# A change to a kernel

A Trainium2 kernel in Tile. Each change is traced through the code before it is run; then its result is given, and at the end why.

## The inputs

From the reference program:

~~~python
D_MODEL = 1024
BATCH = 1
SEQ = 512
DEPTH = 2
GRID_W = 64
CTX_LEN = 256
D_FF = ((8 * D_MODEL // 3 + 255) // 256) * 256
HALF_STEP = 0.5
N_MOD = 9
RMS_EPS = 1e-6
NEG_INF = -1e30
CONV_CH = D_MODEL // 4
CONV_K = 3
POOL_CH = D_MODEL // 4
POOL_WINDOWS = (2, 4, 8, 16)
POOL_GROUP = POOL_CH // 4
NA_HEAD_DIM = 64
NA_CH = D_MODEL // 2
NA_HEADS = NA_CH // NA_HEAD_DIM
NA_KH_MAX = 8
NA_KW = 16
NA_QC = 16
NA_KB = NA_QC + NA_KW - 1
D_MIX = CONV_CH + POOL_CH + NA_CH
OFF_B = CONV_CH
OFF_C = 2 * CONV_CH
OFF_P = 3 * CONV_CH
OFF_Q = 3 * CONV_CH + POOL_CH
OFF_K = OFF_Q + NA_CH
OFF_V = OFF_K + NA_CH
D_IN = OFF_V + NA_CH
kernel_name = 'hybrid_conv_pool_neighbourhood_macaron_dit'
_drawn_inputs = setup_inputs
def setup_inputs(seed: int = 0) -> dict:
    key = jax.random.key(seed)
    ks = jax.random.split(key, 16)
    f32 = jnp.float32
    nrm = lambda k, shape, s: jax.random.normal(k, shape, f32) * s
    return {
        'x': nrm(ks[0], (BATCH, SEQ, D_MODEL), 1.0),
        'c': nrm(ks[1], (BATCH, D_MODEL), 1.0),
        'ctx': nrm(ks[2], (BATCH, CTX_LEN, D_MODEL), 1.0),
        'c_ctx': nrm(ks[3], (D_MODEL,), 1.0),
        'w_mod': nrm(ks[4], (DEPTH, D_MODEL, N_MOD * D_MODEL), 0.5 * D_MODEL ** -0.5),
        'b_mod': nrm(ks[5], (DEPTH, N_MOD * D_MODEL), 0.01),
        'norm_g': 1.0 + nrm(ks[6], (DEPTH, 3, D_MODEL), 0.02),
        'ffn_w_in': nrm(ks[7], (DEPTH, 2, D_MODEL, 2 * D_FF), D_MODEL ** -0.5),
        'ffn_w_out': nrm(ks[8], (DEPTH, 2, D_FF, D_MODEL), D_FF ** -0.5),
        'w_in': nrm(ks[9], (DEPTH, D_MODEL, D_IN), D_MODEL ** -0.5),
        'conv_w': nrm(ks[10], (DEPTH, CONV_K, CONV_CH), CONV_K ** -0.5),
        'pool_w': nrm(ks[11], (DEPTH, len(POOL_WINDOWS), POOL_GROUP, POOL_GROUP), POOL_GROUP ** -0.5),
        'pool_scale': 1.0 + nrm(ks[12], (DEPTH, POOL_CH), 0.1),
        'rpb': nrm(ks[13], (DEPTH, NA_HEADS, 2 * NA_KH_MAX - 1, 2 * NA_KW - 1), 0.1),
        'w_out': nrm(ks[14], (DEPTH, D_MIX, D_MODEL), D_MIX ** -0.5),
        'final_g': 1.0 + nrm(ks[15], (D_MODEL,), 0.02),
    }
def setup_inputs(seed=0):
    import zlib
    import numpy as np
    out = dict(_drawn_inputs(seed))
    spreads = {}
    factors = {'b_mod': 3.664, 'norm_g': 4.777, 'pool_scale': 10.053, 'rpb': 55.624, 'final_g': 8.216}
    for name, (base, spread) in spreads.items():
        noise = np.random.default_rng([zlib.crc32(name.encode()), seed]).standard_normal(out[name].shape)
        drawn = base * np.exp(spread * noise) if base else spread * noise
        out[name] = __import__('jax').numpy.asarray(drawn.astype(out[name].dtype))
    for name, factor in factors.items():
        out[name] = (out[name] * factor).astype(out[name].dtype)
    return out
~~~

## The kernel

This version passes the check below. Parts that the changes do not touch are left out, as marked.

~~~python
import heapq
import numpy as np
import concourse.bass as bass
from concourse import mybir
F32 = mybir.dt.float32
F32R = mybir.dt.float32r
AF = mybir.ActivationFunctionType
OP = mybir.AluOpType
AX = mybir.AxisListType
PSUM = bass.MemoryType.PSUM
DRAM = bass.MemoryType.DRAM
P = 128
D = 1024
KT = 8
NX = 512
NCTX = 256
T = NX + NCTX
NF = 22
DEPTH = 2
EPS = 1e-6
CHUNKS = [[0, 1]] + [list(range(2 + 4 * i, 6 + 4 * i)) for i in range(5)]
UNIT = 1024
FFN_UNITS = 66
MIX_UNITS = 20
LAYER_UNITS = 2 * FFN_UNITS + MIX_UNITS + 8
MIX_TILES = [None, 8, 12, 4, 0, 9, 13, 2, 6, None, 10, 14, 5, 1, 11, 15, 3, 7]
X, C = (0, 512, 0), (512, 256, 1)
XA, XB = (0, 256, 0), (256, 256, 0)
C_C, C_B, C_G, C_FG, C_CW, C_PS, C_PW = 0, 16, 160, 208, 216, 228, 232
NPAR = 232 + 512
K_ID, K_MASK, K_INV, K_EDGE = 0, 128, 224, 226
NCONST = 226 + 32
def flat(ap):
    return ap.rearrange("p a c -> p (a c)")
class Builder:
    NSTG, NHL, NG, NWM = 4, 6, 6, 3
    def __init__(self, tc, nc, ins, out):
        self.tc, self.nc, self.ins, self.out = tc, nc, ins, out
        self.cnt = 0
        self.t = self.base = 0.0
        self.events = []
        self.busy = False
        self.ready = set()
        self.sqs = {}
        self.sq_rest = None
        self.mod_done = set()
    def nm(self, s):
        self.cnt += 1
        return f"{s}_{self.cnt}"
    def bank(self):
        return self.psum.tile([P, 512], F32, tag="b", name=self.nm("b"))
    def tmp(self):
        return self.work.tile([P, 512], F32, tag="tmp", name=self.nm("tmp"))
    def small(self, n):
        return self.pers.tile([P, n], F32, tag="small", bufs=16, name=self.nm("sm"))
    def mixt(self, shape, tag, bufs, dt=F32):
        return self.mix.tile(shape, dt, tag=tag, bufs=bufs, name=self.nm(tag))
    def defer(self, us, fn, tag=None):
        self.cnt += 1
        heapq.heappush(self.events, (max(self.t, self.base) + us, self.cnt, tag, fn))
    def take(self, e):
        self.busy, busy = True, self.busy
        self.base, base = e[0], self.base
        e[3]()
        self.base, self.busy = base, busy
    def adv(self, cols):
        self.t += cols / 2400.0
        while not self.busy and self.events and self.events[0][0] <= self.t:
            self.take(heapq.heappop(self.events))
    def flush(self, until, *tags):
        while not until():
            e = min(x for x in self.events if x[2] in tags)
            self.events.remove(e)
            heapq.heapify(self.events)
            self.take(e)
    def flush_tag(self, tag, *more):
        self.flush(lambda: all(e[2] != tag for e in self.events), tag, *more)
    def flush_all(self):
        while self.events:
            self.take(heapq.heappop(self.events))
    def init_stream(self):
        order = []
        for l in range(DEPTH):
            b = l * LAYER_UNITS
            order += range(b, b + FFN_UNITS + MIX_UNITS)
            wo = list(range(b + FFN_UNITS + MIX_UNITS, b + FFN_UNITS + MIX_UNITS + 8))
            order += wo + wo
            order += range(b + FFN_UNITS + MIX_UNITS + 8, b + LAYER_UNITS)
        self.order = order
        self.w_dma = self.w_split = self.w_used = self.w_base = 0
        self.w_limit = 4
        self.stg, self.hl, self.w_low = {}, {}, {}
    def w_load(self, upto):
        while self.w_dma < min(upto, len(self.order)):
            t = self.pers.tile([P, UNIT], F32, tag="stg", bufs=self.NSTG, name=self.nm("stg"))
            self.nc.sync.dma_start(t, self.ins["w"][self.order[self.w_dma]])
            self.stg[self.w_dma] = t
            self.w_dma += 1
    def w_prep(self, upto):
        while self.w_split < min(upto, self.w_limit, len(self.order)):
            u = self.w_split
            self.w_load(u + 1)
            t = self.pers.tile([P, 2, 8, P], F32R, tag="hl", bufs=self.NHL, name=self.nm("hl"))
            self.nc.scalar.copy(flat(t[:, 0]), self.stg[u])
            self.hl[u] = self.w_low[u] = t
            self.w_split += 1
            self.defer(1.2, lambda u=u: self.w_rest(u), "low")
    def w_rest(self, u):
        if u in self.w_low:
            t = self.w_low.pop(u)
            self.nc.vector.tensor_tensor(flat(t[:, 1]), self.stg.pop(u), flat(t[:, 0]).bitcast(F32), OP.subtract)
            self.defer(1.0, lambda: self.w_load(u + 1 + self.NSTG), "load")
    def w_next(self, more=False):
        if not more:
            self.w_base = self.w_used
        u = self.w_used
        self.w_prep(max(self.w_base + self.NHL - 1, u + 1))
        for i in sorted(self.w_low):
            if i <= u:
                self.w_rest(i)
        self.w_used += 1
        return self.hl.pop(u)
    def w_free(self):
        self.w_base += 1
        self.w_prep(self.w_base + self.NHL - 1)
    def mm(self, w, b, xs, first, last):
        mm = self.nc.tensor.matmul
        whi, wlo = w[:, 0, b, :], w[:, 1, b, :]
        for o, hi, lo in xs:
            mm(o, whi, hi, start=first, stop=False)
            mm(o, whi, lo, start=False, stop=False)
        for o, hi, lo in xs:
            mm(o, wlo, hi, start=False, stop=last)
        self.adv(3 * sum(x[1].shape[-1] for x in xs))
    def mm3(self, o, a, b, first=True, last=True):
        mm = self.nc.tensor.matmul
        mm(o, a[0], b[0], start=first, stop=False)
        mm(o, a[0], b[1], start=False, stop=False)
        mm(o, a[1], b[0], start=False, stop=last)
        n = 1
        for d in b[0].shape[1:]:
            n *= d
        self.adv(3 * n)
    def transposes(self, ps, srcs):
        for i, a in enumerate(srcs):
            self.nc.tensor.transpose(ps[:, i * P:(i + 1) * P], a, self.ident)
        self.adv(260 * len(srcs))
    def split(self, hi, lo, src, wait=1.0, tag="split", after=None):
        self.nc.scalar.copy(hi, src)
        def low():
            self.nc.vector.tensor_tensor(lo, src, hi.bitcast(F32), OP.subtract)
            if after is not None:
                after()
        self.defer(wait, low, tag)
    def mod_put(self, l, c0, n, v, src):
        nc = self.nc
        dst = self.M[l][:, v, c0:c0 + n]
        b = C_B + l * 72 + c0
        slot = c0 // 8
        nc.vector.tensor_tensor(dst, src, self.par[:, b:b + n], OP.add)
        if slot % 3 == 1:
            g = C_G + (l * 3 + slot // 3) * 8 + c0 % 8
            nc.vector.scalar_tensor_tensor(out=dst, in0=dst, scalar=1.0, in1=self.par[:, g:g + n], op0=OP.add, op1=OP.mult)
        elif slot in (2, 8):
            nc.vector.tensor_scalar(dst, dst, 0.5, None, OP.mult)
        self.mod_done.add((l, c0))
    def mod_add(self, acc, k, src):
        for v in range(2):
            sc = self.sc[:, 2 * k + v: 2 * k + v + 1]
            if k == 0:
                self.nc.vector.tensor_scalar(acc[:, v], src, sc, None, OP.mult)
            else:
                self.nc.vector.scalar_tensor_tensor(out=acc[:, v], in0=src, scalar=sc, in1=acc[:, v], op0=OP.mult, op1=OP.add)
    def mod_fold(self, l, c0, n, acc):
        for v in range(2):
            ps = self.bank()
            self.transposes(ps, [acc[:, v, b * P:(b + 1) * P] for b in range(n)])
            r = self.small(4)[:, :n]
            self.nc.vector.tensor_reduce(r, ps[:, :n * P].rearrange("p (b c) -> p b c", b=n), axis=AX.X, op=OP.add)
            self.mod_put(l, c0, n, v, r)
    def mod_acc(self, n):
        return self.wm_pool.tile([P, 2, n * P], F32, tag="acc", bufs=1, name=self.nm("acc"))
    def mod_load(self, l, cb, kh):
        t = self.wm_pool.tile([P, 4, 512], F32, tag="wm", bufs=self.NWM, name=self.nm("wm"))
        self.nc.sync.dma_start(t, self.ins["wm"][l, cb, kh])
        return t
    def mod_chain(self, blocks, first=0, wait=8.0):
# ... lines 188 to 190 left out
        def block(i, w):
# ... lines 192 to 195 left out
            def add(k):
                self.mod_add(acc, k, w[k // 4][:, k % 4, :])
                if k == 4 and more:
                    nxt[0] = self.mod_load(*blocks[i + 1], 0)
            def fold():
                self.mod_fold(l, cb * 4, 4, acc)
                if more:
                    nxt[1] = self.mod_load(*blocks[i + 1], 1)
                    w2 = dict(nxt)
                    self.defer(1.0, lambda: block(i + 1, w2), "mod")
            for k in range(KT):
                self.defer(k * step, lambda k=k: add(k), "mod")
            self.defer(KT * step + 3.0, fold, "mod")
        w = {kh: self.mod_load(*blocks[0], kh) for kh in range(2)}
        self.defer(wait, lambda: block(0, w), "mod")
    def mcol(self, l, v, slot, k):
        self.flush(lambda: any((l, slot * 8 + k - j) in self.mod_done for j in range(k % 4 + 1)), "mod")
        return self.M[l][:, v, slot * 8 + k: slot * 8 + k + 1]
    def sq_add(self, st, k):
# ... lines 215 to 217 left out
        if k == 0:
            a = self.sqs[st] = self.work.tile([P, 512], F32, tag="sqs", bufs=2, name=self.nm("sqs"))
            nc.scalar.activation(a[:, :n], xs, AF.Square)
            return
        a = self.sqs[st]
        sq = self.tmp()
        nc.scalar.activation(sq[:, :n], xs, AF.Square)
        self.sq_flush()
        self.sq_rest = lambda: nc.vector.tensor_tensor(a[:, :n], a[:, :n], sq[:, :n], OP.add)
    def sq_flush(self):
        if self.sq_rest is not None:
            self.sq_rest()
            self.sq_rest = None
    def rstd(self, st):
        nc = self.nc
        nb = st[1] // P
        self.sq_flush()
        a = self.sqs.pop(st)
        ps = self.bank()
        self.transposes(ps, [a[:, b * P:(b + 1) * P] for b in range(nb)])
# ... lines 238 to 247 left out
    def spread(self, st, r):
        bc = self.bank()
        self.transposes(bc, [r[:, b:b + 1].broadcast_to([P, P]) for b in range(st[1] // P)])
        return bc
    def norm_tile(self, l, i, st, bc, k):
        nc = self.nc
        c0, n, v = st
        a, sh = self.mcol(l, v, 3 * i + 1, k), self.mcol(l, v, 3 * i, k)
        t, hf = self.tmp()[:, :n], self.tmp()[:, :n]
        hi, lo = self.hhi[k][:, c0:c0 + n], self.hlo[k][:, c0:c0 + n]
        nc.vector.tensor_tensor(t, self.x[k][:, c0:c0 + n], bc[:, :n], OP.mult)
        nc.scalar.activation(hi, t, AF.Identity, bias=sh, scale=a)
        nc.gpsimd.tensor_scalar(hf, t, a, sh, OP.mult, OP.add)
        def rest():
            nc.vector.tensor_tensor(lo, hf, hi.bitcast(F32), OP.subtract)
            self.ready.add((st, k))
        return rest
    def with_rstd(self, st, then, wait):
        tag = ("norm", st)
        def first():
            r = self.rstd(st)
            self.defer(2.3, lambda: then(self.spread(st, r)), tag)
        self.defer(wait, first, tag)
    def norm(self, l, i, st, wait):
        self.ready -= {(st, k) for k in range(KT)}
        tag = ("norm", st)
        def tiles(bc, k, rest):
            more = self.norm_tile(l, i, st, bc, k) if k < KT else None
            if rest is not None:
                rest()
            if k < KT:
                self.defer(1.3 * st[1] / 512 if k else 0.0, lambda: tiles(bc, k + 1, more), tag)
        self.with_rstd(st, lambda bc: tiles(bc, 0, None), wait)
    def h(self, st, k):
        self.flush(lambda: (st, k) in self.ready, ("norm", st))
        c = slice(st[0], st[0] + st[1])
        return self.hhi[k][:, c], self.hlo[k][:, c]
    def gemm_group(self, st, tiles, ks, wof, src):
        ps = {t: self.bank()[:, :st[1]] for t in tiles}
        for ki, k in enumerate(ks):
            hi, lo = src(k)
            for t in tiles:
                w, b = wof(t, k)
                self.mm(w, b, [(ps[t], hi, lo)], ki == 0, ki == len(ks) - 1)
        return ps
    def gemm_last(self, l, slot, streams, ks, wget, src, then, skip=0, free=0):
        for si, st in enumerate(streams):
            for gr in ((0, 1, 2, 3), (4,), (5,), (6,), (7,)) if si == 0 else ((n,) for n in range(8)):
                if si == 0 and gr[0] < skip:
                    continue
                ps = self.gemm_group(st, gr, ks, wget(gr), lambda k: src(st, k))
                for n in gr:
                    self.x_update(l, slot, st, n, ps[n])
                    self.sq_add(st, n)
                if free and si == len(streams) - 1 and gr[-1] % free == free - 1:
                    self.w_free()
            then(st, self.W1 if si == 0 else self.W2)
    def x_update(self, l, slot, st, n, ps):
        c0, w, v = st
        xs = self.x[n][:, c0:c0 + w]
        self.nc.vector.scalar_tensor_tensor(out=xs, in0=ps, scalar=self.mcol(l, v, slot, n), in1=xs, op0=OP.mult, op1=OP.add)
    def gate(self, f, a_ps, b_ps, c0, n):
        nc = self.nc
        s = self.tmp()[:, :n]
        g = self.g[f]
        hi, lo = g[:, 0, c0:c0 + n], g[:, 1, c0:c0 + n]
        nc.scalar.activation(s, a_ps, AF.Silu)
        def prod():
            nc.vector.tensor_tensor(s, s, b_ps, OP.mult)
            self.defer(0.7, high, "gate")
        def high():
            nc.scalar.copy(hi, s)
            self.defer(0.7, low, "gate")
        def low():
            nc.vector.tensor_tensor(lo, s, hi.bitcast(F32), OP.subtract)
            self.g_cols[f] += n
        self.defer(0.6, prod, "gate")
    def joined(self, streams):
        return (X, C if C in streams else None)
    def ffn_in(self, f, streams):
        wa, wb = self.w_next(), self.w_next(True)
        _, part = self.joined(streams)
        bx = [self.bank() for _ in range(2)]
        bc = self.bank() if part else None
        for w, wt in enumerate((wa, wb)):
            for k in range(KT):
                xs = [(bx[w], self.hhi[k][:, :512], self.hlo[k][:, :512])]
                if part:
                    xs.append((bc[:, w * 256:(w + 1) * 256], self.hhi[k][:, 512:], self.hlo[k][:, 512:]))
                self.mm(wt, k, xs, k == 0, k == KT - 1)
        self.gate(f, bx[0], bx[1], 0, 512)
        if part:
            self.gate(f, bc[:, :256], bc[:, 256:], 512, 256)
    def ffn_in_first(self, fs, streams):
        ws = {}
        for f in fs:
            for w in (0, 1):
                ws[(f, w)] = self.w_next(len(ws) > 0)
        for st in streams:
            ps = self.gemm_group(st, list(ws), range(KT), lambda t, k: (ws[t], k), lambda k: self.h(st, k))
            for f in fs:
                self.gate(f, ps[(f, 0)], ps[(f, 1)], st[0], st[1])
    def ffn_out(self, l, slot, fs, streams, then=None):
# ... lines 351 to 353 left out
        def wof(n, f):
            if n // npu == len(ws):
                ws.append(self.w_next(then is not None and len(ws) > 0))
            return ws[n // npu], (n % npu) * len(fs) + fs.index(f)
        def src(st, f):
            self.flush(lambda: self.g_cols[f] == total, "gate")
            c = slice(st[0], st[0] + st[1])
            return self.g[f][:, 0, c], self.g[f][:, 1, c]
        if then is not None:
            self.gemm_last(l, slot, streams, fs, lambda gr: wof, src, then, free=npu)
            return
        full, part = self.joined(streams)
        for n in range(8):
            bx = self.bank()
            if part and n % 2 == 0:
                bc = self.bank()
            for fi, f in enumerate(fs):
                w, b = wof(n, f)
                xs = [(bx, *src(full, f))]
                if part:
                    xs.append((bc[:, n % 2 * 256:n % 2 * 256 + 256], *src(part, f)))
                self.mm(w, b, xs, fi == 0, fi == len(fs) - 1)
            self.x_update(l, slot, full, n, bx)
# ... lines 377 to 379 left out
    def ffn(self, l, s, streams, mods, then, start=None):
        slot = 2 if s == 0 else 8
        self.g, self.g_cols = {}, dict.fromkeys(range(NF), 0)
        name = f"{l}{s}"
        with self.tc.tile_pool(name="wm" + name, bufs=1, reuse_waits="tile") as self.wm_pool, \
                self.tc.tile_pool(name="g" + name, bufs=1, reuse_waits="tile") as self.gpool:
            if start is not None:
                start()
            else:
                self.mod_chain(mods)
            pending = None
            for ci, fs in enumerate(CHUNKS):
                for f in fs:
                    self.g[f] = self.gpool.tile([P, 2, T], F32R, tag="g", bufs=self.NG, name=self.nm("g"))
                if ci == 0:
                    self.ffn_in_first(fs, streams)
                else:
                    for i, f in enumerate(fs):
                        self.ffn_in(f, streams)
                        if i == (1 if start is not None and ci == 1 else 0):
                            self.ffn_out(l, slot, pending, streams)
                pending = fs
            self.flush_tag("mod")
            self.ffn_out(l, slot, pending, streams, then)
    def project(self, w, streams, step=None):
        pieces = [(st, self.bank()[:, :st[1]]) for st in streams]
        for k in range(KT):
            self.mm(w, k, [(ps, *self.h(st, k)) for st, ps in pieces], k == 0, k == KT - 1)
            if step is not None:
                step(k)
        return pieces
    def values(self, half, w, tiles):
        nc = self.nc
        st = X if tiles[0] < 4 else C
        bs = [self.bank()[:, :256] for _ in tiles]
        for k in range(KT):
            self.h(st, k)
            wt = w[k // 4]
            ws = [flat(wt[:, i])[:, k % 4 * 256:k % 4 * 256 + 256] for i in range(2)]
            for t, o in zip(tiles, bs):
                c = slice(t * P, t * P + P)
                self.mm3(o, (self.hhi[k][:, c], self.hlo[k][:, c]), ws, k == 0, k == KT - 1)
        for b in range(0, len(tiles), 2):
            sb = self.tmp()
            for i in range(2):
                nc.scalar.copy(sb[:, i * 256:(i + 1) * 256], bs[b + i])
            rows = self.vd[tiles[b] * P:(tiles[b] + 2) * P, half * 256:(half + 1) * 256]
            nc.scalar.dma_start(rows.rearrange("(t p) n -> p t n", p=P), sb.rearrange("p (t n) -> p t n", t=2))
    def values_load(self, g):
        nc = self.nc
        vf = self.mixt([P, 10, P], "vf", 1)
        cols = slice(g * P, (g + 1) * P)
        rc = self.vd[0:512, cols].rearrange("(r c) n -> r c n", c=64)
        def load():
            for j in range(4):
                c = (0, 8, 24, 32)[j]
                for rg in range(2):
                    nc.scalar.dma_start(vf[:, 2 * j + rg, :], rc[4 * rg:4 * rg + 4, c:c + 32, :])
            nc.scalar.dma_start(vf[:, 8:10, :], self.vd[512:768, cols].rearrange("(t p) n -> p t n", p=P))
        self.defer(4.0 if g % 2 == 0 else 0.0, load, "attend")
        return vf
    def tables(self, l, g):
        es = []
        src = self.rpbd[l]
        for h in range(2):
            e = self.mixt([P, 512], "E", 2)
            ap = bass.AP(tensor=src.tensor, offset=src.offset + (2 * g + h) * 24 * 1024 + 7 * 64 + 15,
                         ap=[[1024 - 64, 8], [1024 - 1, 16], [1, 496]])
            self.nc.sync.dma_start(e[:, :496], ap)
            es.append(e.rearrange("p (r c) -> p r c", r=8))
        return es
    def qk(self, which, w, streams, dst):
        sc = 0.125 if which == "q" else 1.0
        for st, ps in self.project(w, streams):
            c = slice(st[0], st[0] + st[1])
            hi, lo = dst[0][:, c], dst[1][:, c]
            if which == "q":
                q = self.tmp()[:, :st[1]]
                if st is X:
                    self.nc.scalar.activation(q.rearrange("p (j r c) -> p r j c", j=4, r=8), ps.rearrange("p (r j c) -> p r j c", r=8, j=4),
                                              AF.Copy, scale=sc)
                else:
                    self.nc.scalar.activation(q, ps, AF.Copy, scale=sc)
                ps = q
            self.split(hi, lo, ps, tag="qk")
    def attend(self, l, g, kinds, step, vf, E):
        nc = self.nc
        q, k = self.q, self.k
        items = [(kind, h) for kind in kinds for h in range(2)]
        st, pts = {}, {}
        vhl = []
        def load_v():
            vhl.append(self.mixt([P, 2, 10, P], "vhl", 1, F32R))
            self.split(vhl[0][:, 0], vhl[0][:, 1], vf, 1.5, "attend")
        def scores(i):
            kind, h = items[i]
            r = slice(64 * h, 64 * h + 64)
            s = self.bank()
            if kind < 4:
                b0 = (0, 8, 24, 32)[kind]
                parts = [(lambda t: t[r, P * kind:P * kind + P],
                          lambda t: t[r, 0:512].rearrange("p (r c) -> p r c", c=64)[:, :, b0:b0 + 32]),
                         (lambda t: t[r, P * kind:P * kind + P], lambda t: t[r, 512:768])]
            else:
                parts = [(lambda t, u=u: t[r, 512 + u * P:512 + (u + 1) * P], lambda t: t[r, 512:768]) for u in range(2)]
            for j, (qf, kf) in enumerate(parts):
                self.mm3(s[:, j * 256:(j + 1) * 256], [qf(t) for t in q], [kf(t) for t in k])
            st[i] = s
        def soft(i):
            kind, h = items[i]
            s = st[i]
            p = self.mixt([P, 512], "p", self.NPB)
            m, nm, sm = self.small(2), self.small(2), self.small(2)
            if kind < 4:
                bt = self.mixt([P, 8, 32], "bt", 2)
                o, mk = (16, 8, 8, 0)[kind], (0, 1, 1, 2)[kind]
                mask = self.con[:, K_MASK + 32 * mk:K_MASK + 32 * mk + 32].unsqueeze(1).broadcast_to([P, 8, 32])
                nc.gpsimd.tensor_tensor(bt, E[h][:, :, o:o + 32], mask, OP.add)
                sl = p[:, 0:256]
                nc.vector.tensor_reduce(m[:, 1:2], s[:, 256:512], axis=AX.X, op=OP.max)
                nc.vector.tensor_tensor_reduce(out=sl, in0=s[:, 0:256], in1=flat(bt), scale=1.0,
                                               scalar=m[:, 1:2], op0=OP.add, op1=OP.max, accum_out=m[:, 0:1])
                nc.vector.tensor_scalar(nm[:, 0:1], m[:, 0:1], -1.0, None, OP.mult)
                nc.scalar.activation(p[:, 0:256], sl, AF.Exp, bias=nm[:, 0:1], accum_out=sm[:, 0:1])
                nc.scalar.activation(p[:, 256:512], s[:, 256:512], AF.Exp, bias=nm[:, 0:1], accum_out=sm[:, 1:2])
            else:
                nc.vector.tensor_reduce(nm, s.rearrange("p (u c) -> p u c", u=2), axis=AX.X, op=OP.max, negate=True)
                for u in range(2):
                    c = slice(u * 256, (u + 1) * 256)
                    nc.scalar.activation(p[:, c], s[:, c], AF.Exp, bias=nm[:, u:u + 1], accum_out=sm[:, u:u + 1])
            st[i] = (p, sm)
        def scale(i):
            kind, h = items[i]
            p, sm = st[i]
            m = self.small(2)
            if kind < 4:
                nc.vector.tensor_tensor(m[:, 1:2], sm[:, 0:1], sm[:, 1:2], OP.add)
                nc.vector.reciprocal(m[:, 0:1], m[:, 1:2])
                nc.vector.tensor_scalar(p, p, m[:, 0:1], None, OP.mult)
            else:
                nc.vector.reciprocal(m, sm)
                for u in range(2):
                    c = slice(u * 256, (u + 1) * 256)
                    nc.vector.tensor_scalar(p[:, c], p[:, c], m[:, u:u + 1], None, OP.mult)
            st[i] = p
        def flip(i):
            kind, h = items[i]
            p = st.pop(i)
            ps = self.bank()
            self.transposes(ps, [p[:, c * P:(c + 1) * P] for c in range(4)])
            if h == 0:
                pts[i // 2] = self.mixt([P, 2, 4, 2, P], "pt", 2, F32R)
            pt = pts[i // 2]
            if kind < 4:
                src = ps.rearrange("p (c n) -> p c n", c=4)
                hi, lo = pt[:, 0, :, h, :], pt[:, 1, :, h, :]
            else:
                src = ps.rearrange("p (u c n) -> p c u n", u=2, c=2)
                v = pt.rearrange("p s (c hh) u n -> p s c hh u n", c=2)
                hi, lo = v[:, 0, :, h], v[:, 1, :, h]
            self.defer(0.5, lambda: self.split(hi, lo, src, 0.8, "attend"), "attend")
        def apply(j):
            kind = items[2 * j][0]
            pt = pts.pop(j)
            o = self.bank()
            v = vhl[0]
            y = self.y_tile(4 + g)
            if kind < 4:
                for c in range(4):
                    t = 2 * kind + c if c < 2 else 6 + c
                    self.mm3(o[:, :256], (v[:, 0, t], v[:, 1, t]), [flat(pt[:, i, c]) for i in range(2)], c == 0, c == 3)
                for h in range(2):
                    r = slice(64 * h, 64 * h + 64)
                    nc.scalar.copy(y[r, 0:512].rearrange("p (r c) -> p r c", c=64)[:, :, 16 * kind:16 * kind + 16],
                                   o[r, h * P:(h + 1) * P].rearrange("p (r c) -> p r c", c=16))
            else:
                pv = pt.rearrange("p s (c hh) u n -> p s c (hh u n)", c=2)
                for c in range(2):
                    self.mm3(o, (v[:, 0, 8 + c], v[:, 1, 8 + c]), [pv[:, i, c] for i in range(2)], c == 0, c == 1)
                for h in range(2):
                    r = slice(64 * h, 64 * h + 64)
                    nc.scalar.copy(y[r, 512:768], o[r, h * 256:(h + 1) * 256])
        def begin(i):
            scores(i)
            self.defer(0.7, lambda: soft(i), "attend")
            self.defer(self.L1, lambda: scale(i), "attend")
            self.defer(self.L2, lambda: fold(i), "attend")
        def fold(i):
            flip(i)
            if i % 2 == 1:
                self.defer(self.L3, lambda: apply(i // 2), "attend")
        self.defer(self.LV if g % 2 == 0 else 0.0, load_v, "attend")
        for i in range(len(items)):
            self.defer(0.5 + i * step, lambda i=i: begin(i), "scores")
    def conv_in(self, streams):
        nc = self.nc
        z = self.mixt([P, 772], "z", 2)
        for c in (0, 513, 770):
            nc.vector.memset(z[:, c:c + 1], 0.0)
        for st, ps in self.project(self.w_next(), streams):
            p = 1 if st is X else 514
            nc.scalar.copy(z[:, p:p + st[1]], ps)
        for st, ps in self.project(self.w_next(), streams):
            p = 1 if st is X else 514
            nc.vector.tensor_tensor(z[:, p:p + st[1]], z[:, p:p + st[1]], ps, OP.mult)
        self.z = z
    def conv_out(self, l, j, streams):
        nc = self.nc
        z = self.z
        cw = [self.par[:, C_CW + (l * 2 + j) * 3 + i:C_CW + (l * 2 + j) * 3 + i + 1] for i in range(3)]
        n = 769 if len(streams) == 2 else 512
        u = self.mixt([P, 772], "z", 2)
        nc.vector.tensor_scalar(u[:, 1:1 + n], z[:, 1:1 + n], cw[1], None, OP.mult)
        for i in (0, 2):
            nc.vector.scalar_tensor_tensor(out=u[:, 1:1 + n], in0=z[:, i:i + n], scalar=cw[i], in1=u[:, 1:1 + n], op0=OP.mult, op1=OP.add)
        for st, ps in self.project(self.w_next(), streams):
            p = 1 if st is X else 514
            nc.vector.tensor_tensor(self.y_tile(j)[:, st[0]:st[0] + st[1]], u[:, p:p + st[1]], ps, OP.mult)
    def pool(self, l, j, streams, step=None):
# ... lines 599 to 603 left out
        def begin(st, ps):
            c0, n, _ = st
            W = n + 24
            a, b = (self.mixt([P, 544], "pl", 2) for _ in range(2))
            v = self.tmp()[:, :n]
            nc.vector.memset(a[:, 0:12], 0.0)
            nc.vector.memset(a[:, 12 + n:W], 0.0)
            nc.scalar.copy(a[:, 12:12 + n], ps)
            nc.scalar.copy(v, ps)
            tt, tc = nc.vector.tensor_tensor, nc.vector.tensor_copy
            lower, upper = slice(0, 64), slice(64, 128)
            steps = [lambda: tt(b[:, 1:W], a[:, 0:W - 1], a[:, 1:W], OP.add)]
            d = 1
            if j == 1:
                steps += [lambda: tt(a[:, 2:W - 1], b[:, 1:W - 2], b[:, 3:W], OP.add),
                          lambda: tt(b[:, 4:W - 3], a[:, 2:W - 5], a[:, 6:W - 1], OP.add)]
                d = 4
            def ends():
                tt(a[:, 12:20], a[:, 12:20], edge[:, 0:8], OP.mult)
                tt(a[:, 4 + n:12 + n], a[:, 4 + n:12 + n], edge[:, 8:16], OP.mult)
            def less():
                nc.vector.scalar_tensor_tensor(out=v, in0=a[:, 12:12 + n], scalar=inv, in1=v, op0=OP.mult, op1=OP.subtract)
            def last():
                o = self.bank()
                nc.tensor.matmul(o[:, :n], pw, v, start=True, stop=True)
                self.adv(4 * n)
                nc.scalar.activation(self.y_tile(2 + j)[:, c0:c0 + n], o[:, :n], AF.Copy, scale=psc)
            steps += [lambda: tc(a[lower, 12:12 + n], b[lower, 12:12 + n]),
                      lambda: tt(a[upper, 12:12 + n], b[upper, 12 - d:12 - d + n], b[upper, 12 + d:12 + d + n], OP.add),
                      ends, less]
            for i, f in enumerate(steps):
                self.defer(1.2 + i * 1.2, f, "pool")
            self.defer(2.5 + len(steps) * 1.2, last, "pool")
        for i, (st, ps) in enumerate(self.project(self.w_next(), streams, step)):
            self.defer(0.3 + 12.0 * i, lambda st=st, ps=ps: begin(st, ps), "pool")
    def mixing(self, l, want):
        nc = self.nc
        both = len(want) == 2
        step = self.STEP[0 if both else 1]
        kinds = [0, 1, 2, 3, 4] if both else [0, 1, 2, 3]
        cols = T if both else NX
        self.vd = self.dram.tile([T, 512], F32, tag="vd", name=self.nm("vd"))
        qt = lambda n: [self.mixt([P, T], f"{n}{i}", 1, F32R) for i in range(2)]
        vf = {}
        for g in range(4):
            if g == 0:
                wv = [self.w_next(), self.w_next(True)]
                self.values(0, wv, (0, 1, 2, 3))
                E = self.tables(l, 0)
                self.q, self.k = qt("q"), qt("k")
                wq, wk = self.w_next(True), self.w_next(True)
                self.qk("q", wq, [X], self.q)
                self.qk("k", wk, [X], self.k)
                self.values(0, wv, (4, 5))
                vf[0] = self.values_load(0)
                if both:
                    self.qk("q", wq, [C], self.q)
                self.qk("k", wk, [C], self.k)
                self.y = {}
                for i, k in enumerate((4, 0, 5, 6, 2, 7, 1, 3)):
                    self.defer(i * 3.0, lambda k=k: self.park(k, cols), "park")
                self.flush_tag("qk")
            else:
                if g == 2:
                    wv = [self.w_next(), self.w_next(True)]
                    self.values(1, wv, (0, 1, 2, 3))
                    self.values(1, wv, (4, 5))
                w = self.w_next()
                pieces = []
                self.flush_tag("scores", "attend")
                E = self.tables(l, g)
                vf[g] = self.values_load(g)
                q, k = qt("q"), qt("k")
                self.qk("q", w, want, q)
                self.qk("k", self.w_next(), [X, C], k)
                self.flush_tag("qk")
                self.flush_tag("attend")
                self.q, self.k = q, k
            self.attend(l, g, kinds, step, vf[g], E)
            if g % 2 == 0:
                self.conv_in(want)
            else:
                self.conv_out(l, g // 2, want)
                self.pool(l, g // 2, want, self.y_step(cols) if g == 3 else None)
    def park(self, k, cols):
        self.nc.sync.dma_start(self.xd[k, :, :cols], self.x[k][:, :cols])
        self.y[k] = self.xy.tile([P, T], F32, tag="xy", name=self.nm("y"))
    def y_tile(self, k):
        self.flush(lambda: k in self.y, "park")
        return self.y[k]
    def y_split(self, k):
        nc = self.nc
        cols = self.y_cols
        self.split(self.hhi[k][:, :cols], self.hlo[k][:, :cols], self.y[k][:, :cols], 1.0, ("y", k))
        x = self.xy.tile([P, T], F32, tag="xy", name=self.nm("x"))
        self.xs[k] = x
        self.defer(3.0, lambda: nc.sync.dma_start(x[:, :cols], self.xd[k, :, :cols]), "x")
    def y_step(self, cols):
        self.y_cols, self.xs = cols, {}
        def step(k):
            if k in (0, 1, 4, 5, 6):
                self.defer(1.0, lambda: self.y_split(k), ("y", k))
        return step
    def mix_out(self, l, streams, then):
        ws = {}
        def wget(gr):
            for n in gr:
                ws[n] = self.w_next(n > gr[0])
            return lambda n, k: (ws[n], k)
        def y(st, k):
            if k not in self.xs and k in (2, 3, 7):
                if k == 7:
                    self.flush_tag("scores", "attend")
                self.flush_tag("attend" if k == 7 else "pool")
                self.y_split(k)
            self.flush_tag(("y", k))
            c = slice(st[0], st[0] + st[1])
            return self.hhi[k][:, c], self.hlo[k][:, c]
        st = streams[0]
        ps = self.gemm_group(st, (0, 1, 2, 3), [0, 1, 4, 5, 6, 2, 3, 7], wget((0, 1, 2, 3)), lambda k: y(st, k))
# ... lines 724 to 728 left out
        self.gemm_last(l, 5, streams, range(KT), wget, y, then, skip=4)
    def start(self):
        nc = self.nc
        w = {}
        def load(*idx):
            for i in idx:
                w[i] = self.wm_pool.tile([P, 8, 256], F32, tag="wm", bufs=self.NWM, name=self.nm("wm"))
                nc.sync.dma_start(w[i], self.ins["wm0"][i])
        def products(i):
            ps = self.bank()
            for k in range(KT):
                nc.tensor.matmul(ps[:2, :256], self.sc[:, 2 * k: 2 * k + 2], w[i][:, k, :], start=(k == 0), stop=(k == KT - 1))
            return ps
        def columns(c0, ps):
            row = self.tmp()
            nc.scalar.copy(row[:2, :256], ps[:2, :256])
            pc = self.bank()
            for b in range(2):
                nc.tensor.transpose(pc[:, 2 * b: 2 * b + 2], row[:2, b * P:(b + 1) * P], self.ident[:2, :2])
            for v in range(2):
                self.mod_put(0, c0, 2, v, pc[:, v:4:2])
        def tiles(st, ks):
            rest = None
            for k in ks:
                more = self.norm_tile(0, 0, st, bc[st], k)
                if rest is not None:
                    rest()
                rest = more
            rest()
# ... lines 758 to 762 left out
        ps = [products(0), products(1)]
# ... lines 764 to 774 left out
        def group(g):
            acc = self.mod_acc(2)
            for kk in range(KT):
                self.mod_add(acc, kk, w[2 * g][:, kk, :])
            ps = products(2 * g + 1)
            load(*((5, 6), (7,), ())[g - 1])
            columns(8 + 2 * g, ps)
            self.mod_fold(0, 2 * g, 2, acc)
            tiles(X, (2 * g, 2 * g + 1))
        def context():
            self.w_limit = len(self.order)
            self.w_prep(6)
            for k in range(KT):
                self.sq_add(C, k)
            bc[C] = self.spread(C, self.rstd(C))
            tiles(C, range(KT))
# ... lines 791 to 794 left out
    def build(self):
        tc, nc = self.tc, self.nc
        self.NPB, self.L1, self.L2, self.L3, self.LV = 3, 3.5, 6.0, 4.0, 12.0
        self.W1, self.W2 = 1.5, 8.0
        self.STEP = (4.0, 3.6)
        self.mod_step = 1.5
        with tc.tile_pool(name="psum", bufs=8, space=PSUM, reuse_waits="tile") as self.psum, \
                tc.tile_pool(name="dram", bufs=1, space=DRAM) as self.dram, \
                tc.tile_pool(name="pers", bufs=1) as self.pers, \
                tc.tile_pool(name="xy", bufs=8) as self.xy, \
                tc.tile_pool(name="work", bufs=5, reuse_waits="tile") as self.work, \
                tc.manual_schedule():
            pers = self.pers
            self.par = pers.tile([P, NPAR], F32, name="par")
            self.con = pers.tile([P, NCONST], F32, name="con")
# ... lines 810 to 812 left out
            self.sc = pers.tile([P, 16], F32, name="sc")
            nc.scalar.activation(self.sc, self.par[:, C_C:C_C + 16], AF.Silu)
            self.M = [pers.tile([P, 2, 72], F32, name=f"M{l}") for l in range(DEPTH)]
            self.hhi = [pers.tile([P, T], F32R, name=f"hhi{k}") for k in range(KT)]
            self.hlo = [pers.tile([P, T], F32R, name=f"hlo{k}") for k in range(KT)]
            self.rpbd = [self.dram.tile([8, 24, 1024], F32, name=f"rpbd{l}") for l in range(DEPTH)]
            self.xd = self.dram.tile([KT, P, T], F32, name="xd")
            self.x = [self.xy.tile([P, T], F32, tag="xy", name=self.nm("x")) for _ in range(KT)]
            self.init_stream()
            for l in range(DEPTH):
# ... lines 823 to 828 left out
                with tc.tile_pool(name=f"mix{l}", bufs=1, reuse_waits="tile") as self.mix:
# ... lines 830 to 834 left out
    def finish(self, st, wait):
        nc = self.nc
        c0, n, _ = st
        def last(bc):
            for k in range(KT):
                o = self.tmp()[:, :n]
                fg = self.par[:, C_FG + k:C_FG + k + 1]
                nc.vector.scalar_tensor_tensor(out=o, in0=self.x[k][:, c0:c0 + n], scalar=fg, in1=bc[:, :n], op0=OP.mult, op1=OP.mult)
                nc.sync.dma_start(self.out[k, :, c0:c0 + n], o)
        self.with_rstd(st, last, wait)
def _weights(ffn_w_in, ffn_w_out, w_in, w_out):
    units = []
    def ffn(l, s):
# ... lines 848 to 850 left out
        def outs(fs):
            c = b[fs].transpose(1, 2, 0, 3).reshape(P, -1, UNIT)
            units.extend(c[:, i] for i in range(c.shape[1]))
        for ci, fs in enumerate(CHUNKS):
            for i, f in enumerate(fs):
                units.extend(a[f])
                if i == (1 if l == s == 0 and ci == 1 else 0) and pend is not None:
                    outs(pend)
            pend = fs
        outs(pend)
    for l in range(DEPTH):
# ... lines 862 to 864 left out
        for t in MIX_TILES:
            if t is None:
                vs = w[:, :, 16 + 2 * v:18 + 2 * v].reshape(2, 4, P, 2 * P).transpose(0, 2, 1, 3).reshape(2, P, UNIT)
                units.extend(vs)
                v += 1
            else:
                units.append(w[:, :, t].transpose(1, 0, 2).reshape(P, UNIT))
        w = w_out[l].reshape(KT, P, 8, P)
        for n in range(8):
            units.append(w[:, :, n].transpose(1, 0, 2).reshape(P, UNIT))
        ffn(l, 1)
    return np.stack(units)
def _columns(a):
    return np.ascontiguousarray(a.reshape(-1, P).T)
def _params(c, c_ctx, b_mod, norm_g, final_g, conv_w, pool_scale, pool_w):
# ... lines 880 to 888 left out
    for l in range(DEPTH):
        for g in range(4):
            r = slice(64 * (g % 2), 64 * (g % 2) + 64)
            pw[r, l * 2 + g // 2, r] = pool_w[l, g]
    par[:, C_PW:C_PW + 512] = pw.reshape(P, 512)
    return par
def _constants():
# ... lines 896 to 898 left out
    i = np.arange(32)[None, :]
    for m, lo in enumerate((np.maximum(qc - 8, 0), qc, np.minimum(qc + 8, 16))):
        con[:, K_MASK + 32 * m:K_MASK + 32 * m + 32] = np.where((i >= lo) & (i < lo + 16), 0.0, -1e30)
    for j in range(2):
        for half in range(2):
# ... lines 904 to 911 left out
def kernel(x, c, ctx, c_ctx, w_mod, b_mod, norm_g, ffn_w_in, ffn_w_out, w_in, conv_w, pool_w, pool_scale, rpb, w_out, final_g):
# ... lines 913 to 931 left out
    for n, a in host.items():
        a = np.ascontiguousarray(a)
        arrays[f"in_{n}_dram"] = a
        ins[n] = nc.dram_tensor(f"in_{n}_dram", a.shape, mybir.dt.from_np(a.dtype), kind="ExternalInput").ap()
    out = nc.dram_tensor("out_0_dram", (KT, P, NX), F32, kind="ExternalOutput").ap()
# ... lines 937 to 941 left out
~~~

## The check

Each version is built for the chip and then run in the instruction-level simulator with its race detector on. The run must end, and the outputs must be finite and agree with the reference within bounds. A version can fail by a data race, a semaphore race, a deadlock, NaN or inf, wrong values, a read of memory that it has not written, or a refusal by the build. The simulator fills memory that was never written with NaN and refuses most reads of bytes that still belong to an earlier tile. Tile gives a tile its slot at its first write; tiles of one tag take their slots in the order in which the code first writes them, while other ready work may be reordered; a deadlock over slots is found when the kernel is built.

## Change 1, to the kernel above

~~~diff
--- before.py
+++ after.py
@@ -427,7 +427,7 @@
             nc.scalar.dma_start(rows.rearrange("(t p) n -> p t n", p=P), sb.rearrange("p (t n) -> p t n", t=2))
     def values_load(self, g):
         nc = self.nc
-        vf = self.mixt([P, 10, P], "vf", 1)
+        vf = self.mixt([P, 10, P], "vf", 2)
         cols = slice(g * P, (g + 1) * P)
         rc = self.vd[0:512, cols].rearrange("(r c) n -> r c n", c=64)
         def load():
@@ -448,42 +448,66 @@
             self.nc.sync.dma_start(e[:, :496], ap)
             es.append(e.rearrange("p (r c) -> p r c", r=8))
         return es
-    def qk(self, which, w, streams, dst):
-        sc = 0.125 if which == "q" else 1.0
+    def qk_tiles(self):
+        self.q = [self.mixt([P, T], f"q{h}", 1, F32R) for h in range(2)]
+        self.kh = [self.mixt([P, T], f"kh{h}", 1, F32R) for h in range(2)]
+        self.kl = [self.mixt([P, T], f"kl{h}", 1, F32R) for h in range(2)]
+        for h in range(2):
+            r = slice(64 - 64 * h, 128 - 64 * h)
+            self.nc.vector.memset(self.kl[h][r, :].bitcast(F32), 0.0)
+    def qk(self, which, w, streams):
+        nc = self.nc
+        halves = (slice(0, 64), slice(64, 128))
+        def query(q, c):
+            for h in range(2):
+                nc.scalar.copy(self.q[h][halves[h], c], q[halves[h]])
+            def low():
+                for h in range(2):
+                    r = halves[h]
+                    nc.vector.tensor_tensor(self.q[h][halves[1 - h], c], q[r], self.q[h][r, c].bitcast(F32), OP.subtract)
+            self.defer(1.0, low, "qk")
+        def key(ps, c):
+            for h in range(2):
+                nc.scalar.copy(self.kh[h][halves[h], c], ps[halves[h]])
+            def low():
+                for h in range(2):
+                    r = halves[h]
+                    nc.vector.tensor_tensor(self.kl[h][r, c], ps[r], self.kh[h][r, c].bitcast(F32), OP.subtract)
+                for h in range(2):
+                    nc.gpsimd.tensor_copy(self.kh[h][halves[1 - h], c], self.kh[h][halves[h], c])
+            self.defer(1.0, low, "qk")
         for st, ps in self.project(w, streams):
             c = slice(st[0], st[0] + st[1])
-            hi, lo = dst[0][:, c], dst[1][:, c]
-            if which == "q":
-                q = self.tmp()[:, :st[1]]
-                if st is X:
-                    self.nc.scalar.activation(q.rearrange("p (j r c) -> p r j c", j=4, r=8), ps.rearrange("p (r j c) -> p r j c", r=8, j=4),
-                                              AF.Copy, scale=sc)
-                else:
-                    self.nc.scalar.activation(q, ps, AF.Copy, scale=sc)
-                ps = q
-            self.split(hi, lo, ps, tag="qk")
+            if which == "k":
+                key(ps, c)
+                continue
+            q = self.tmp()[:, :st[1]]
+            if st is X:
+                nc.scalar.activation(q.rearrange("p (j r c) -> p r j c", j=4, r=8), ps.rearrange("p (r j c) -> p r j c", r=8, j=4),
+                                     AF.Copy, scale=0.125)
+            else:
+                nc.scalar.activation(q, ps, AF.Copy, scale=0.125)
+            query(q, c)
     def attend(self, l, g, kinds, step, vf, E):
         nc = self.nc
-        q, k = self.q, self.k
+        q, kh, kl = self.q, self.kh, self.kl
         items = [(kind, h) for kind in kinds for h in range(2)]
         st, pts = {}, {}
-        vhl = []
-        def load_v():
-            vhl.append(self.mixt([P, 2, 10, P], "vhl", 1, F32R))
-            self.split(vhl[0][:, 0], vhl[0][:, 1], vf, 1.5, "attend")
         def scores(i):
             kind, h = items[i]
-            r = slice(64 * h, 64 * h + 64)
             s = self.bank()
             if kind < 4:
                 b0 = (0, 8, 24, 32)[kind]
-                parts = [(lambda t: t[r, P * kind:P * kind + P],
-                          lambda t: t[r, 0:512].rearrange("p (r c) -> p r c", c=64)[:, :, b0:b0 + 32]),
-                         (lambda t: t[r, P * kind:P * kind + P], lambda t: t[r, 512:768])]
-            else:
-                parts = [(lambda t, u=u: t[r, 512 + u * P:512 + (u + 1) * P], lambda t: t[r, 512:768]) for u in range(2)]
-            for j, (qf, kf) in enumerate(parts):
-                self.mm3(s[:, j * 256:(j + 1) * 256], [qf(t) for t in q], [kf(t) for t in k])
+                qs = [q[h][:, P * kind:P * kind + P]] * 2
+                ks = [lambda t: t[:, 0:512].rearrange("p (r c) -> p r c", c=64)[:, :, b0:b0 + 32], lambda t: t[:, 512:768]]
+            else:
+                qs = [q[h][:, 512 + u * P:512 + (u + 1) * P] for u in range(2)]
+                ks = [lambda t: t[:, 512:768]] * 2
+            for j in range(2):
+                o = s[:, j * 256:(j + 1) * 256]
+                nc.tensor.matmul(o, qs[j], ks[j](kh[h]), start=True, stop=False)
+                nc.tensor.matmul(o, qs[j], ks[j](kl[h]), start=False, stop=True)
+            self.adv(1024)
             st[i] = s
         def soft(i):
             kind, h = items[i]
@@ -527,38 +551,34 @@
             p = st.pop(i)
             ps = self.bank()
             self.transposes(ps, [p[:, c * P:(c + 1) * P] for c in range(4)])
+            pt = pts[i] = self.mixt([P, 512], "pt", 3)
+            if kind < 4:
+                src, dst = ps, pt
+            else:
+                src = ps.rearrange("p (u c n) -> p c u n", u=2, c=2)
+                dst = pt.rearrange("p (c u n) -> p c u n", u=2, c=2)
             if h == 0:
-                pts[i // 2] = self.mixt([P, 2, 4, 2, P], "pt", 2, F32R)
-            pt = pts[i // 2]
-            if kind < 4:
-                src = ps.rearrange("p (c n) -> p c n", c=4)
-                hi, lo = pt[:, 0, :, h, :], pt[:, 1, :, h, :]
-            else:
-                src = ps.rearrange("p (u c n) -> p c u n", u=2, c=2)
-                v = pt.rearrange("p s (c hh) u n -> p s c hh u n", c=2)
-                hi, lo = v[:, 0, :, h], v[:, 1, :, h]
-            self.defer(0.5, lambda: self.split(hi, lo, src, 0.8, "attend"), "attend")
+                self.defer(0.5, lambda: nc.scalar.copy(dst, src), "attend")
+            else:
+                self.defer(0.5, lambda: nc.vector.tensor_copy(dst, src), "attend")
         def apply(j):
             kind = items[2 * j][0]
-            pt = pts.pop(j)
+            pt = [pts.pop(2 * j + h) for h in range(2)]
             o = self.bank()
-            v = vhl[0]
             y = self.y_tile(4 + g)
+            n = 4 if kind < 4 else 2
+            w = 512 // n
+            for h in range(2):
+                r = slice(64 * h, 64 * h + 64)
+                for c in range(n):
+                    t = (2 * kind + c if c < 2 else 6 + c) if kind < 4 else 8 + c
+                    nc.tensor.matmul(o[r, :w], vf[:, t, r], pt[h][:, c * w:(c + 1) * w], start=c == 0, stop=c == n - 1)
+            self.adv(2600)
             if kind < 4:
-                for c in range(4):
-                    t = 2 * kind + c if c < 2 else 6 + c
-                    self.mm3(o[:, :256], (v[:, 0, t], v[:, 1, t]), [flat(pt[:, i, c]) for i in range(2)], c == 0, c == 3)
-                for h in range(2):
-                    r = slice(64 * h, 64 * h + 64)
-                    nc.scalar.copy(y[r, 0:512].rearrange("p (r c) -> p r c", c=64)[:, :, 16 * kind:16 * kind + 16],
-                                   o[r, h * P:(h + 1) * P].rearrange("p (r c) -> p r c", c=16))
-            else:
-                pv = pt.rearrange("p s (c hh) u n -> p s c (hh u n)", c=2)
-                for c in range(2):
-                    self.mm3(o, (v[:, 0, 8 + c], v[:, 1, 8 + c]), [pv[:, i, c] for i in range(2)], c == 0, c == 1)
-                for h in range(2):
-                    r = slice(64 * h, 64 * h + 64)
-                    nc.scalar.copy(y[r, 512:768], o[r, h * 256:(h + 1) * 256])
+                nc.scalar.copy(y[:, 0:512].rearrange("p (r c) -> p r c", c=64)[:, :, 16 * kind:16 * kind + 16],
+                               o[:, :P].rearrange("p (r c) -> p r c", c=16))
+            else:
+                nc.scalar.copy(y[:, 512:768], o[:, :256])
         def begin(i):
             scores(i)
             self.defer(0.7, lambda: soft(i), "attend")
@@ -568,7 +588,6 @@
             flip(i)
             if i % 2 == 1:
                 self.defer(self.L3, lambda: apply(i // 2), "attend")
-        self.defer(self.LV if g % 2 == 0 else 0.0, load_v, "attend")
         for i in range(len(items)):
             self.defer(0.5 + i * step, lambda i=i: begin(i), "scores")
     def conv_in(self, streams):
@@ -643,22 +662,21 @@
         kinds = [0, 1, 2, 3, 4] if both else [0, 1, 2, 3]
         cols = T if both else NX
         self.vd = self.dram.tile([T, 512], F32, tag="vd", name=self.nm("vd"))
-        qt = lambda n: [self.mixt([P, T], f"{n}{i}", 1, F32R) for i in range(2)]
+        self.qk_tiles()
         vf = {}
         for g in range(4):
             if g == 0:
                 wv = [self.w_next(), self.w_next(True)]
                 self.values(0, wv, (0, 1, 2, 3))
                 E = self.tables(l, 0)
-                self.q, self.k = qt("q"), qt("k")
                 wq, wk = self.w_next(True), self.w_next(True)
-                self.qk("q", wq, [X], self.q)
-                self.qk("k", wk, [X], self.k)
+                self.qk("q", wq, [X])
+                self.qk("k", wk, [X])
                 self.values(0, wv, (4, 5))
                 vf[0] = self.values_load(0)
                 if both:
-                    self.qk("q", wq, [C], self.q)
-                self.qk("k", wk, [C], self.k)
+                    self.qk("q", wq, [C])
+                self.qk("k", wk, [C])
                 self.y = {}
                 for i, k in enumerate((4, 0, 5, 6, 2, 7, 1, 3)):
                     self.defer(i * 3.0, lambda k=k: self.park(k, cols), "park")
@@ -673,12 +691,10 @@
                 self.flush_tag("scores", "attend")
                 E = self.tables(l, g)
                 vf[g] = self.values_load(g)
-                q, k = qt("q"), qt("k")
-                self.qk("q", w, want, q)
-                self.qk("k", self.w_next(), [X, C], k)
+                self.qk("q", w, want)
+                self.qk("k", self.w_next(), [X, C])
                 self.flush_tag("qk")
                 self.flush_tag("attend")
-                self.q, self.k = q, k
             self.attend(l, g, kinds, step, vf[g], E)
             if g % 2 == 0:
                 self.conv_in(want)
~~~

### Trace

1. Hunks in order.
- `values_load`: tag `vf` goes from 1 to 2 slots of [P, 10, P] F32.
- `qk_tiles`: six F32R tiles [P, 768], tags `q0/q1`, `kh0/kh1`, `kl0/kl1`, plus a memset of half of each `kl`.
- `qk`: writes packed halves on ScalarE, VectorE and GpSimd.
- `attend`: `load_v` and `vhl` go; `scores` issues four F32R matmuls with K=128.
- `flip`: one F32 `pt` [P, 512] per item, 3 slots, with one copy.
- `apply`: F32 matmuls into `o[r, :w]`, then one full-height copy to `y`.
- `mixing`: tiles are made once per layer; `qt` goes.

2. Space in `mix`, bytes per partition. Removed: `vhl` 10240 and `pt` 2×8192 = 16384. Added: `pt` 3×2048 = 6144, one `vf` slot 5120, two more T-wide tiles 6144. Net: −9216. The pool shrinks.

3. Packed product, h=0. `query` writes rows 0:64 of `q[0]` with the rounded high part. `low` writes rows 64:128 with `q[0:64] - q[0][0:64]`. `key` writes `kh[0]` rows 0:64 high, then `tensor_copy` repeats them into rows 64:128. `kl[0]` rows 0:64 hold the low part. Its rows 64:128 come from the memset, since `slice(64 - 0, 128 - 0)` is 64:128. The contraction over 128 rows gives qhi·khi + qlo·khi, then qhi·klo + qlo·0. These are the same three products as the old `mm3`. For h=1 the memset covers 0:64 and the data rows are 64:128, the mirror image.

4. Are all those bytes written before `scores`? Key columns 0:512 and 512:768 are written in every group. Query columns 512:768 are written only when `both`, and kind 4 exists only then. `self.flush_tag("qk")` runs before each `attend`, so the deferred lows and GpSimd copies have been emitted. The memset covers every column of its half and nothing later writes there, so it still holds for g=1..3.

5. Operand rules. `low` for keys has one PSUM input `ps[r]` and one SBUF input, which keeps within VectorE's single PSUM input. `low` for queries has two SBUF inputs, `q[r]` and `self.q[h][r, c]`, both starting at 0 or both at 64. That is the same-quadrant condition in the Trainium skill's "VectorE: DVE Perf Modes". Only the output starts elsewhere. GpSimd reads and writes SBUF only.

6. The GpSimd copy moves rows 0:64 to 64:128. The Trainium skill's "GPSIMD Engine Reference" warns that consecutive Pool instructions do not order the cores when one reads partitions another core wrote. Here copy h=0 touches `kh[0]` and copy h=1 touches `kh[1]`, and each source half comes from ScalarE. Neither reads the other's output, and Tile's semaphores order the producer. That page does not state whether a plain copy may shift partitions, so a small doubt remains. The same kind of doubt attaches to the memset through `.bitcast(F32)` on a tile that an F32R matmul reads: the value is zero and therefore already exact, and the Trainium skill does not say whether a producer check exists.

7. The q/k tiles now persist across groups. Can group g+1 overwrite what group g still reads? Before `self.qk("q", w, want)` stands `self.flush_tag("scores", "attend")`, which loops until no "scores" event remains. All eight or ten `scores(i)` of the old group are thus emitted, and Tile orders the new writes after those matmuls as WAR. The leftover attend events (`soft`, `scale`, `flip`, `apply`) never touch q or k.

8. `vf` lifetime. Group 0 applies read slot 0. During g=1, `values_load(1)` takes slot 1 while remaining group 0 applies may be pending; two slots cover that. `self.flush_tag("attend")` in g=1 empties them before g=2 loads slot 0 again. Is the load emitted before an apply? For g=0 it is deferred by 4.0, while the first apply is due at 0.5 + step + 6 + 4, over 14 after a later start. For g>0 the "attend" flush emits the load before `attend` is called. All 10 blocks are filled by the eight window DMAs and the `8:10` DMA.

9. `pt` ring of 3, step 3.6. The copy of item i is due at 3.6i + 7.0; apply j at 7.2j + 14.1.
- Items 0, 1, 2: copies at 7.0, 10.6, 14.2 into fresh slots.
- Item 3 reuses item 0's slot at 17.8; apply 0 at 14.1 is 3.7 earlier.
- Item 4 reuses item 1's slot at 21.4, also read by apply 0.
- Item 5 reuses item 2's slot at 25.0; apply 1 is at 21.3.
- Last, item 7 (j=3) reuses item 4's slot at 32.2; apply 2 is at 28.5.

At step 4.0 the margin is 4.5. Could lateness eat 3.7? Single jumps are 0.96 (`3 * 768`), 0.43 for scores or flip, and 1.08 for apply. Flushes over "scores","attend" pop in time order. Sums near 3.7 in one place look unlikely, so no copy precedes the apply it must follow.

10. Flip layout. Kind <4: chunk c of `ps` is keys by queries, copied straight; `pt[h][:, c*128:...]` meets `vf[:, t, r]` with t = 2·kind, 2·kind+1, 8, 9. Kind 4: source order (u c n) becomes (c u n), so `c * 256` gives both query blocks for key tile 8+c. p itself is ordered u·256 + key, which agrees.

11. `apply` in PSUM: the stationary operand is 128 keys × 64 dims, and the output is 64 partitions starting at 0 or 64. The h=0 chain ends before the h=1 chain starts. The Trainium skill's "PSUM" page says a start clears only the quadrants written, so the h=1 start leaves partitions 0–63 alone. Widths are 128 or 256 fp32, within one bank. Both operands are F32, a mix-free pair as in the `pool` matmul. `o[:, :P]` is then fully written, and the copy to `y` spans the same rows and columns as the two old ones.

12. Other waits. The `flip` bank is now released at +0.5 instead of +1.3, so PSUM pressure falls. `tmp` and `ps` in `qk` are held for 1.0 as before. `pts` keys 2j and 2j+1 are both set by `flip` before `apply`. `LV` is left unused. Smaller `adv` values shift deferred work slightly. The left-out lines of `pool`, `mix_out`, `mod_chain` and `build` are not judged.

13. Weighing. No fault was found. The riskiest new access is the reuse of the persistent q/kh/kl tiles across groups, closed by `self.flush_tag("scores", "attend")` ahead of the new `qk` calls. What remains is a build refusal over the bitcast memset or the partition-shifting copy, or a slot cycle on `pt` if events run very late. The forecast is a pass.

Verdict before the run: it passes the check (chance of passing: 80 in 100).

### Result

The version passed the check.

## Why change 1 passed

A near version deadlocked:

~~~text
DeadlockException: Deadlock detected!
Tile vf_1264_5962 (needed by I-5974, InstDMACopy from kernel.py::437) is waiting for a slot of tag 'vf' of pool 'mix0' (bufs=1); all of that tag's slots are held by vf_1079_5470.
Tile stg_1280_6068 (needed by I-6069, InstDMACopy from kernel.py::96) is waiting for a slot of tag 'stg' of pool 'pers' (bufs=4); all of that tag's slots are held by stg_1131_5600, stg_1132_5602, stg_1169_5720, stg_1270_5995.
If the tiles on a line above must be live at the same time, raise bufs= for their tag or give some of them another tag.
  line 953, in kernel: with tile.TileContext(nc) as tc:
~~~

From that version to this one:

~~~diff
--- before.py
+++ after.py
@@ -428,5 +428,5 @@
     def values_load(self, g):
         nc = self.nc
-        vf = self.mixt([P, 10, P], "vf", 1)
+        vf = self.mixt([P, 10, P], "vf", 2)
         cols = slice(g * P, (g + 1) * P)
         rc = self.vd[0:512, cols].rearrange("(r c) n -> r c n", c=64)
~~~

The weakest place is the lifetime of `vf`. In the passing kernel `load_v` copied `vf` into `vhl`, so one `vf` slot was free again soon. After the change `apply` reads `vf[:, t, r]` itself, so the tile lives until its group's last `apply`.

For g>0, `self.flush_tag("scores", "attend")` stops once no "scores" event is left, and late `apply` events of group g-1 stay pending. `values_load(g)` then queues its load, for odd g with a delay of 0.0. That load comes ahead of those applies in the code's order.

With one slot, the load's `nc.scalar.dma_start` waits for a slot that only later instructions can free. The message says this: `vf_1264_5962` waits and `vf_1079_5470` holds the only slot. The line on `stg` is likely a consequence, since work behind the blocked load cannot finish and free its slots.

Only `"vf", 2` differs. The new tile takes the other slot, and `self.flush_tag("attend")` after the `qk` calls emits every old `apply` before the next group's load. Two slots are therefore enough. The rule comes from the message together with the code: where an engine's order is fixed, as under `tc.manual_schedule()` here, a slot must not need a reader that depends on work emitted behind the waiting write on the same engine.

The trace in hindsight. Step 8 decided it: it lets `values_load(1)` take slot 1 while group 0 applies may be pending, and the flush frees slot 0 before g=2. Step 13 nevertheless ranks the q/kh/kl reuse as riskiest; the near run shows the `vf` slot was the tighter place.

The sums in steps 2 and 9 recount to −9216 bytes and to margins of 3.7 and 4.5.

Step 9 ends on a guess, "look unlikely". The pass settles that the `pt` ring of 3 does not deadlock here, and that the build accepts the bitcast memset of step 6 and the partition-shifting copy. How that copy behaves on a chip is not run. Step 12 leaves the unprinted lines unjudged.

To carry over. When a change drops an intermediate copy so that late consumers read the loaded tile directly, compare the emission order of the next load with the last deferred reader, and count the slots the tag needs across that overlap.
